# A change to a kernel

A Trainium2 kernel in raw Bass. Each change is traced through the code before it is run; then its result is given, and at the end why.

## The inputs

From the reference program:

~~~python
D_MODEL = 1024
BATCH = 1
SEQ = 256
DEPTH = 2
N_MIXERS = 4
D_FF = 2816
MEM_LEN = 256
X_HEADS = 4
X_HEAD_DIM = 128
X_WIDTH = X_HEADS * X_HEAD_DIM
POOL_WINDOWS = (2, 4, 8, 16)
POOL_GROUPS = len(POOL_WINDOWS)
POOL_GROUP_DIM = D_MODEL // POOL_GROUPS
DIFF_HEAD_DIM = 64
DIFF_HEADS = D_MODEL // (2 * DIFF_HEAD_DIM)
DIFF_QK = DIFF_HEADS * 2 * DIFF_HEAD_DIM
DIFF_V = DIFF_HEADS * 2 * DIFF_HEAD_DIM
Q_BLOCK = 128
MLSTM_HEADS = 4
MLSTM_HEAD_DIM = D_MODEL // MLSTM_HEADS
MLSTM_CONV = 4
MLSTM_CHUNK = 64
GLA_HEADS = 4
GLA_KEY_DIM = D_MODEL // 2 // GLA_HEADS
GLA_VALUE_DIM = D_MODEL // GLA_HEADS
GLA_GATE_RANK = 16
GLA_TAU = 16.0
GLA_CHUNK = 64
NORM_EPS = 1e-6
SUBLN_EPS = 1e-5
POOL_IN = D_MODEL + X_WIDTH
DIFF_IN = 2 * DIFF_QK + DIFF_V + X_WIDTH
MLSTM_IN = 4 * D_MODEL + 2 * MLSTM_HEADS + X_WIDTH
GLA_IN = 2 * GLA_HEADS * GLA_KEY_DIM + 2 * D_MODEL + GLA_GATE_RANK + X_WIDTH
MIX_OUT = D_MODEL + X_WIDTH
DEPTH_2 = 1
HEAD_DIM = 64
MOBA_HEADS = 8
def setup_inputs(seed=0):
    out = dict(first_inputs(seed))
    for name, value in second_inputs(seed + 1).items():
        if name != "x":
            out[name + "_2"] = value
    return out
def setup_inputs(seed=0):
    import zlib
    import numpy as np
    out = dict(_drawn_inputs(seed))
    spreads = {}
    factors = {'mem_norm_g': 6.435,
     'b_ada_2': 3.271,
     'norm_attn_2': 6.142,
     'norm_ffn_2': 6.134,
     'norm_final_2': 2.776}
    for name, (base, spread) in spreads.items():
        noise = np.random.default_rng([zlib.crc32(name.encode()), seed]).standard_normal(out[name].shape)
        drawn = base * np.exp(spread * noise) if base else spread * noise
        out[name] = __import__('jax').numpy.asarray(drawn.astype(out[name].dtype))
    for name, factor in factors.items():
        out[name] = (out[name] * factor).astype(out[name].dtype)
    return out
~~~

## The kernel

This version passes the check below. Parts that the changes do not touch are left out, as marked.

~~~python
import math
import concourse.bass as bass
from concourse import mybir
from contextlib import ExitStack
F32 = mybir.dt.float32
F32R = mybir.dt.float32r
I32 = mybir.dt.int32
U32 = mybir.dt.uint32
ALU = mybir.AluOpType
ACT = mybir.ActivationFunctionType
AX = mybir.AxisListType
D = 1024
T = 256
KT = D // 128
FF = 2816
FT = FF // 128
# ... lines 17 to 27 left out
def program(nc, a, out):
# ... lines 29 to 35 left out
    ident = sb("ident", [128, 128])
    ones = sb("ones", [128, 128])
    cols = sb("cols", [128, 104])
# ... lines 39 to 43 left out
    rstd = sb("rstd", [128, T])
# ... lines 45 to 47 left out
    M = sb("M", [128, 3072 + 8704])
    WR = sb("WR", [128, 2, 4096], F32, stage_a)
    WH = sb("WH", [128, 2, 2048], F32R, stage_a)
    WL = sb("WL", [128, 2, 2048], F32R, stage_a)
    hTh = sb("hTh", [128, KT, T], F32R, stage_a)
    hTl = sb("hTl", [128, KT, T], F32R, stage_a)
    actH = sb("actH", [128, FT, T], F32R, stage_a)
# ... lines 55 to 81 left out
    P = PA + [PX[:, i // 2, (i % 2) * 512:(i % 2) * 512 + 512] for i in range(4)]
# ... lines 83 to 85 left out
    def view(at, *shape):
        n = math.prod(shape)
        v = M[:, at:at + n]
        if len(shape) == 1:
            return v
        names = "abcd"[:len(shape)]
        return v.rearrange(f"p ({' '.join(names)}) -> p {' '.join(names)}",
                           **dict(zip(names[1:], shape[1:])))
# ... lines 94 to 99 left out
    MX = 3072
    xin, memin, memT = view(MX, 2, D), view(MX + 2048, 2, D), view(MX + 4096, KT, T)
    rows1 = view(MX + 6144, 128)
    rows2 = view(MX + 6272, 128)
# ... lines 104 to 114 stand in the diff
    xq1 = view(MX + 6144, 4, T)
    dist = view(MX + 7168, 128 + T)
    bias1 = view(MX + 7680, 2, 128 + T)
    otok = view(MX, 8, 2, 128)
# ... lines 119 to 131 left out
    rcol = small[:, 40:42]
# ... lines 133 to 153 left out
    hot = view(MX + 6144, 16, 16)
    gfin = view(MX + 6144, D)
    eidx = view(MX + 8192, 256).bitcast(I32)
    gate = view(MX + 8448, 2, 8, 16)
    gatec = view(MX + 8448, 256)
    G_NORM, G_MEM, G_POOL, G_ATT, G_FFN, G_C, G_FIN, G_DIFF = 0, 48, 56, 64, 72, 80, 88, 96
# ... lines 160 to 166 stand in the diff
        sk_landed sk_tr sk_ready htok_tr htok_ready htok_moved xtok_tr xtok_ready sk_scores s_ready gdiff_ready gexp_ready gate_ready
        index_ready dots_ready gelu_ready coef_ready diag_ready v_used g2_diag g2_tr g2_ready gfin_landed
        update_done sqs_ready rstd_made prod_ready rcol_tr rcol_ready m2_ready xf_ready fss_ready fstd_ready y_ready stored peer_free""".split()
    S = {n: sem(n) for n in names}
# ... lines 171 to 197 left out
    def add_rows(w, kts):
        for i in range(0, len(kts), 2):
            parts = [kview(w)[:, k:k + 2, :] for k in kts[i:i + 2]]
            chunks.append(("rows", len(parts), parts, None))
    phases = {}
    state = dict(U=0, C=0, E=4)
    def phase(name, add):
        c0 = len(chunks)
        add()
        n = sum(c[1] for c in chunks[c0:])
        phases[name] = dict(U=state["U"], C=c0, n=n, nc=len(chunks) - c0)
        state["U"] += n
    def cols_phase(name, w, starts, index=False):
        def add():
# ... lines 212 to 218 left out
    def ffn(i, f):
# ... lines 220 to 223 left out
        phase(f"up{i}{f}", up)
        phases[f"up{i}{f}"]["E"] = state["E"]
        state["E"] += phases[f"up{i}{f}"]["n"]
        phase(f"down{i}{f}", lambda: add_rows(a["ffn_w_down"][i, f], range(0, FT, 2)))
    ffn(0, 0)
# ... lines 229 to 241 stand in the diff
    DIFF_ORDER = "x0 x1 q0 k0 v0 q1 k1 q2 k2 v1 q3 k3 v2 v3".split()
    cols_phase("diff_in", a["diff_w_in"][0], [dict(q=0, k=1024, v=2048, x=3072)[o[0]] + 256 * int(o[1]) for o in DIFF_ORDER])
    phase("diff_out", lambda: add_rows(a["diff_w_out"][0], [8, 10, 0, 2, 4, 6]))
    ffn(1, 1)
# ... lines 246 to 262 left out
    ATT = dict(mem0=0, mem1=4, diff=8, moba=16, dsa=24)
    NORMS = dict(up00=(0, G_NORM, 0), mem=(1, G_MEM, 1), pool_in=(2, G_NORM + 8, 2), up01=(3, G_NORM + 16, 3),
                 up10=(4, G_NORM + 24, 4), diff_in=(5, G_NORM + 32, 5), up11=(6, G_NORM + 40, 6), final=(7, G_FIN, None),
                 in2=(8, None, 7), wq=(9, None, 8))
    def operands(name):
        if name == "pool_in":
# ... lines 269 to 275 stand in the diff
        return P[3] if name.startswith("up") else P[6]
    HN = dict(mem=0, in2=1, wq=2)
    LAM_INIT = 0.8 - 0.6 * math.exp(-0.3 * 1)
    diff_posted = {o: phases["diff_in"]["E"] + j + 1 for j, o in enumerate(DIFF_ORDER)}
    def heads_of(kind):
        if kind in ("mem0", "mem1"):
# ... lines 282 to 288 stand in the diff
    PAIRS = 8
    PAIR_SUM = [slice(0, 128), slice(128, W2)]
    def panels(a):
        return LB[:, a % 2].rearrange("p a b -> p (a b)")[:, 0:2 * W2].rearrange("p (c n) -> p c n", c=2)
# ... lines 293 to 301 left out
    def dest_in2(j):
        i, part = divmod(j - 2, 3)
        if part == 2:
            return hV[:, :, i * 256:i * 256 + 256]
# ... lines 306 to 312 stand in the diff
    OUT2_SLOTS = {5: 0, 6: 1, 7: 2}
    def rb(x):
        return 16 * (x % 2)
# ... lines 316 to 329 left out
    def _(sp):
# ... lines 331 to 338 left out
        for r, at, src, n in loads:
            sp.dma_start(r[at:at + n, :], src).then_inc(S["rows_landed"], 16)
        def load(c):
            kind, n, parts, special = chunks[c]
            if c >= 2:
                sp.wait_ge(S["lo_ready"], last_half[c - 2] + 1)
            for q, src in enumerate(parts):
                sp.dma_start(raw_dst_of(c % 2, kind, q), src).then_inc(raw_landed[c % 2], 16)
# ... lines 347 to 381 left out
    def _(pool):
        chain = Chain(pool, S["pool_chain"])
        pool.dma_start(rel_tabs, a["rel_bias_2"].unsqueeze(1).broadcast_to([16, 8, 32])).then_inc(S["rel_spread"], 16)
        chain(nc.gpsimd.memset(ident[:], 0.0))
        nc.gpsimd.affine_select(out=ident[:], in_=ident[:], compare_op=ALU.not_equal, fill=1.0, base=0,
                                pattern=[[-1, 128]], channel_multiplier=1).then_inc(S["iden_ready"], 1)
# ... lines 388 to 403 left out
        base = chain.n
        def ada_piece(dram, buf, steps, landed, sums):
            for q in range(4):
                pool.dma_start(adaW[:], dram(q)).then_inc(S["ada_landed"], 16)
                pool.wait_ge(S["ada_landed"], landed(q))
                nc.gpsimd.tensor_tensor(adaW[:], adaW[:], cb, ALU.mult).then_inc(S["pool_chain"], 1)
                pool.wait_ge(S["pool_chain"], steps(3 * q + 1))
                nc.gpsimd.tensor_tensor(adaW[:, 0:4], adaW[:, 0:4], adaW[:, 4:8], ALU.add).then_inc(S["pool_chain"], 1)
                pool.wait_ge(S["pool_chain"], steps(3 * q + 2))
                nc.gpsimd.tensor_tensor(adaW[:, 0:2], adaW[:, 0:2], adaW[:, 2:4], ALU.add).then_inc(S["pool_chain"], 1)
                pool.wait_ge(S["pool_chain"], steps(3 * q + 3))
                nc.gpsimd.tensor_tensor(adaS[:, buf, q * 128:q * 128 + 128], adaW[:, 0], adaW[:, 1], ALU.add)\
                    .then_inc(S["ada_sum"], 1)
                pool.wait_ge(S["ada_sum"], sums(q + 1))
        for n in range(2):
            ada_piece(lambda q: wada[:, :, n * 512 + q * 128:n * 512 + q * 128 + 128], n,
# ... lines 420 to 432 stand in the diff
                    i = 2 * first + m
                    pool.wait_ge(S["ada_done"], r * 2 + (i - 1))
                    nc.gpsimd.tensor_tensor(small[:, 61:62], ones[:, 0:1], ones[:, 0:1], ALU.add)
                    ada_piece(lambda q: wada[:, :, bass.ds(r * 1024 + (i * 512 + q * 128), 128)], m,
                              lambda k: r * 24 + (base + 12 * i + k), lambda q: r * 128 + (i * 64 + 16 * q + 16),
# ... lines 438 to 440 left out
        chain.n = base + 12 * 4
        for t, cols_of_t in enumerate(PAIR_SUM):
# ... lines 443 to 445 left out
            chain(nc.gpsimd.affine_select(out=dist[:, cols_of_t], in_=dist[:, cols_of_t], compare_op=ALU.is_ge, fill=-NEG,
                                          base=128 * t, pattern=keys, channel_multiplier=1))
# ... lines 448 to 452 left out
        for h in range(2, 8):
            pool.wait_ge(S["logits_ready"], ATT["diff"] + h - 1)
# ... lines 455 to 463 left out
        pool.wait_ge(S["o_ready"], ATT["moba"])
# ... lines 465 to 467 left out
        nc.gpsimd.affine_select(out=score[:], in_=score[:], compare_op=ALU.is_ge, fill=NEG, base=0,
                                pattern=[[128, 2], [-1, T]], channel_multiplier=1).then_inc(S["masked_ready"], 1)
# ... lines 470 to 483 left out
        def gather_u(n):
# ... lines 485 to 488 left out
            if n == EARLY:
                pool.wait_ge(S["half_used"], len(half_of))
# ... lines 491 to 495 left out
        nc.gpsimd.iota(iota16, pattern=[[1, 16]], base=0, channel_multiplier=0,
                       allow_small_or_imprecise_dtypes=True).then_inc(S["iota_ready"], 1)
# ... lines 498 to 503 left out
    def _(pe):
        mm = nc.tensor.matmul
        def product(o, wh, wl, xh, xl, first, last, skip=False):
            mm(o, wh, xh, start=first, stop=False, skip_group_check=skip)
            mm(o, wh, xl, start=False, stop=False, skip_group_check=skip)
            return mm(o, wl, xh, start=False, stop=last, skip_group_check=skip)
        def cols_half(U, u, E, e, wait_bank=True, pieces=None, between=None, name=None):
            xh, xl = operands(name)
            pe.wait_ge(S["lo_ready"], U + 1)
            if wait_bank:
                pe.wait_ge(S["bank_free"], E + 1 - banks(name))
# ... lines 515 to 517 left out
            for i, (b, k) in enumerate(order):
                if i == KT and between:
                    between()
                if pieces is not None and i % 4 == 0:
                    pe.wait_ge(S["hl_ready"], 4 * pieces + k // 2 + 1)
                c = k * 256 + b * 128
                last = product(P[bank0(name) + e][:, b * 256:b * 256 + 256], WH[:, u, c:c + 128], WL[:, u, c:c + 128],
                               xh[:, k], xl[:, k], k == 0 and (b == 0 or pieces is None), k == KT - 1, pieces is not None)
# ... lines 526 to 538 stand in the diff
            last.then_inc(S["half_used"], 1)
        def rows_half(U, kt0, first, last_half):
            pe.wait_ge(S["lo_ready"], U + 1)
            def one(kk, d):
                k, c = kt0 + kk, kk * 1024 + d * 128
                return product(P[d // 2][:, (d % 2) * 256:(d % 2) * 256 + 256], WH[:, U % 2, c:c + 128],
                               WL[:, U % 2, c:c + 128], actH[:, k], actL[:, k], first and kk == 0 and d % 2 == 0,
                               last_half and kk == 1, True)
            if last_half:
                for d in range(KT):
                    for kk in range(2):
                        last = one(kk, d)
                    if d % 2 and d < KT - 1:
                        last.then_inc(S["update_done"], 1)
            else:
                for kk in range(2):
                    for d in range(KT):
                        last = one(kk, d)
            last.then_inc(S["half_used"], 1)
        def ada(name, h):
            i = ADA.get((name, h))
            if i is None:
# ... lines 561 to 567 stand in the diff
            if name.startswith("down"):
                pe.wait_ge(S["bank_free"], phases["up" + name[4:]]["E"] + FT)
            for j in range(4):
                last = mm(bank[:, j:j + 1], adaS[:, i % 2, j * 128:j * 128 + 128], ones[:, 0:1], start=True, stop=True)
            last.then_inc(S["ada_done"], 1)
# ... lines 573 to 581 left out
        def split_ready(name):
            pe.wait_ge(S["hl_ready"], 4 * (NORMS[name][2] + 1))
        def first_halves(name):
            n, _, m = NORMS[name]
            U, E = phases[name]["U"], phases[name]["E"]
            def statistics():
# ... lines 588 to 590 left out
                mm(stat_bank(name)[:, 0:T], ones[:], NT[:, 0], start=True, stop=True).then_inc(S["ss_ready"], 1)
# ... lines 592 to 612 left out
        def attention(units, dense):
            def scores(x, before=None):
# ... lines 615 to 618 left out
                if x["diff"]:
                    pe.wait_ge(S["bank_free"], max(x["need"], x["need_k"]))
# ... lines 621 to 642 left out
                        last = nc.tensor.transpose(P[x["base"] + 2][:, s * T + t * 128:s * T + t * 128 + 128],
                                                   LB[:, a % 2, t, s * 128:s * 128 + 128], ident[:])
                last.then_inc(S["tr_done"], 1)
            def weighted(x):
# ... lines 647 to 650 left out
                if x["diff"]:
# ... lines 652 to 656 left out
                    mm(P[7][:, 128:256], pt[:, 256:384], v[:, 1], start=False, stop=True).then_inc(S["o_done"], 1)
# ... lines 658 to 671 left out
        def half(name, j):
            p = phases[name]
            if is_values(name, j):
                values_half(p["U"] + j, p["E"] + j, name)
            else:
                cols_half(p["U"] + j, (p["U"] + j) % 2, p["E"] + j, (p["E"] + j) % 2, name=name)
            ada(name, j)
# ... lines 679 to 693 left out
        nc.tensor.transpose(P[0][:, 128:176], rows2[0:48, :], ident[0:48, 0:48]).then_inc(S["cols_tr"], 1)
        def mem_transposes():
            pe.wait_ge(S["mem_landed"], 16)
            pe.wait_ge(S["x_ready"], 4)
            pe.wait_ge(S["cols_ready"], 1)
            pe.wait_ge(S["std_ready"], 1)
            rows_to_columns(memin, "mem_tr")
        def mem_statistics(v):
            if v == 4:
                pe.wait_ge(S["std_ready"], 1)
                pe.wait_ge(S["sqs_ready"], NORMS["mem"][2] + 1)
                pe.wait_ge(S["bank_free"], phases["up00"]["E"] + FT)
                mm(P[6][:, 0:T], ones[:], NT[:, 0], start=True, stop=True).then_inc(S["ss_ready"], 1)
# ... lines 707 to 710 left out
        for l in range(2):
            p = phases[f"kv{l}"]
            for j in range(2):
                U, E = p["U"] + j, p["E"] + j
                cols_half(U, U % 2, E, E % 2)
# ... lines 716 to 739 stand in the diff
            rows_half(p["U"] + v, 2 * v, False, v == 3)
            ada("pool_out", v)
        ffn(0, 1)
# ... lines 743 to 752 stand in the diff
            if v == 0:
                pe.wait_ge(S["bank_free"], phases["diff_in"]["E"] + 14)
                pe.wait_ge(S["mod_ready"], 10)
            if v >= 2:
                pe.wait_ge(S["on_lo"], v - 1)
            rows_half(phases["diff_out"]["U"] + v, 8 + 2 * v if v < 2 else 2 * v - 4, v == 0, v == 5)
        def subnorm(b):
            pe.wait_ge(S["on_ready"], b + 1)
            pe.wait_ge(*((S["logits_ready"], ATT["moba"]) if b == 0 else (S["o_ready"], ATT["moba"])))
# ... lines 762 to 780 left out
        pe.wait_ge(S["mod_ready"], 12)
        pe.wait_ge(S["std_ready"], NORMS["final"][0])
        for q in range(4):
            for i, (b, squares) in enumerate(((6, NT), (7, NT2))):
                pe.wait_ge(S["sq_ready"], 4 * NORMS["final"][0] + 2 * q + i + 1)
# ... lines 786 to 791 left out
        U, E = p["U"] + 1, p["E"] + 1
        u, o = U % 2, P[bank0("in2") + E % 2]
        pe.wait_ge(S["lo_ready"], U + 1)
        pe.wait_ge(S["bank_free"], E - 1)
# ... lines 796 to 798 left out
        for t in range(2):
            for k in range(KT):
                w = slice(k * 256 + 128, k * 256 + 132)
                xh, xl = hTh[:, k, t * 128:t * 128 + 128], hTl[:, k, t * 128:t * 128 + 128]
# ... lines 803 to 806 left out
        last.then_inc(S["half_used"], 1)
        half("in2", 2)
        pe.wait_ge(S["ik_sq"], 1)
        mm(P[6][:, 0:T], ones[:], relu2[:, 0], start=True, stop=True).then_inc(S["ik_ss"], 1)
# ... lines 811 to 843 left out
        def pair_weighted(i):
# ... lines 845 to 847 left out
            for c in range(2):
                r, h = slice(64 * c, 64 * c + 64), 2 * i + c
                mm(P[7][r, T:2 * T], hV[:, 0, h * 64:h * 64 + 64], PTP[:, a % 2, c * T:c * T + T], start=True, stop=False,
                   skip_group_check=True)
# ... lines 852 to 858 left out
        for i in range(PAIRS + 1):
            if i + 1 < PAIRS:
                pair_scores(i + 1)
            fill = IN2_SLOTS.get(i, [])
# ... lines 863 to 949 left out
    def _(act):
        copy = ACT.Copy
        def split(U):
            if U >= len(half_of):
                return
            c, h = half_of[U]
            kind = chunks[c][0]
            if U >= 2:
                act.wait_ge(S["half_used"], U - 1)
            act.wait_ge(raw_landed[c % 2], slot_loads[c])
            if kind == "group":
                nc.scalar.activation(WH[:, U % 2, 0:1024], WR[:, c % 2, h * 1024:h * 1024 + 1024], copy).then_inc(S["hi_ready"], 1)
            else:
                nc.scalar.activation(split_view(WH, U % 2, kind), raw(c % 2, kind, h), copy).then_inc(S["hi_ready"], 1)
# ... lines 964 to 968 left out
        def norm(name, src, ready, base, between=None):
# ... lines 970 to 983 left out
        def late_norm(name, base):
            n, gain, m = NORMS[name]
            xh = operands(name)[0]
# ... lines 987 to 1009 left out
        def ffn(i, f, base, first=None, between=None):
# ... lines 1011 to 1041 left out
        def attention(units, dense, late=lambda i: None):
# ... lines 1043 to 1064 left out
            def pt(x):
# ... lines 1066 to 1069 left out
                if x["diff"]:
                    nc.scalar.activation(PTS[:, a % 2].rearrange("p a b -> p (a b)")[:, 0:W2], P[6][:, 0:W2], copy).then_inc(S["pt_ready"], 1)
                    return
                nc.scalar.activation(PTS[:, a % 2].rearrange("p a b -> p (a b)"), P[x["base"] + 2][:], copy).then_inc(S["pt_ready"], 1)
            def result(x):
                a = x["a"]
                act.wait_ge(S["o_done"], a + 1)
                if x["diff"]:
                    h = x["head"]
                    nc.scalar.activation(otok[:, h].rearrange("p a b -> p (a b)"), P[7][:, 0:T], copy).then_inc(S["o_ready"], 1)
                    act.wait_ge(S["o_ready"], a + 1)
# ... lines 1081 to 1089 left out
                nc.scalar.activation(actH[r0:r1, x["tile"]], P[x["base"] + 3][r0:r1, 0:T], copy).then_inc(S["o_hi"], 1)
# ... lines 1091 to 1102 left out
        act.dma_start(lamw, a["diff_lambda"][0].partition_broadcast(128)).then_inc(S["lam_landed"], 16)
        act.wait_ge(S["const_ready"], 1)
        act.wait_ge(S["cols_ready"], 1)
        def silu_c():
            nc.scalar.activation(silc[:], cols[:, G_C:G_C + KT], ACT.Silu).then_inc(S["silc_ready"], 1)
        def mem_norm(v):
            if v == -1:
                for q in range(4):
                    act.wait_ge(S["mem_tr"], q + 1)
                    nc.scalar.activation(memT[:, 2 * q:2 * q + 2].rearrange("p a b -> p (a b)"), P[q][:], copy).then_inc(S["mem_in"], 1)
# ... lines 1113 to 1119 left out
            if v == 6:
                act.wait_ge(S["half_used"], phases["down00"]["U"])
                for q in range(4):
                    act.wait_ge(S["hn_ready"], 4 * HN["mem"] + q + 1)
                    nc.scalar.activation(hTh[:, 2 * q:2 * q + 2], NT[:, 2 * q:2 * q + 2], copy).then_inc(S["hh_ready"], 1)
        ffn(0, 0, 0, silu_c, mem_norm)
        act.wait_ge(S["hl_ready"], 8)
        late_norm("pool_in", X_AFTER["down00"] - 4)
        for v in range(8):
            split(phases["kv0"]["U"] + v + 2)
        p = phases["pool_in"]
# ... lines 1131 to 1154 stand in the diff
        ffn(0, 1, X_AFTER["pool_out"] - 4)
        ffn(1, 0, X_AFTER["down01"] - 4)
        act.wait_ge(S["lam_ready"], 1)
        nc.scalar.activation(small[:, 2:4], small[:, 0:2], ACT.Exp).then_inc(S["lam_exp"], 1)
        late_norm("diff_in", X_AFTER["down10"] - 4)
# ... lines 1160 to 1201 left out
        nc.scalar.activation(rstd2, rstd2, ACT.Sqrt, bias=eps[:, 0:1], scale=1.0 / D).then_inc(S["std_ready"], 1)
# ... lines 1203 to 1210 left out
        act.wait_ge(S["bank_free"], p["E"] + 2)
# ... lines 1212 to 1214 left out
        nc.scalar.activation(rstd[:], P[6][:, 0:T], ACT.Sqrt, bias=eps[:, 0:1], scale=1.0 / 128).then_inc(S["ik_std"], 1)
# ... lines 1216 to 1248 left out
        for i in range(PAIRS + 1):
# ... lines 1250 to 1253 left out
            fill = IN2_SLOTS.get(i, [])
# ... lines 1255 to 1341 left out
    def _(dve):
        chain = Chain(dve, S["dve_chain"])
        tt, ts, stt = nc.vector.tensor_tensor, nc.vector.tensor_scalar, nc.vector.scalar_tensor_tensor
        def split(U):
            if U >= len(half_of):
                return
            c, h = half_of[U]
            kind = chunks[c][0]
            dve.wait_ge(S["hi_ready"], U + 1)
            if kind == "group":
                tt(WL[:, U % 2, 0:1024], WR[:, c % 2, h * 1024:h * 1024 + 1024], WH[:, U % 2, 0:1024].bitcast(F32), ALU.subtract)\
                    .then_inc(S["lo_ready"], 1)
            else:
                tt(split_view(WL, U % 2, kind), raw(c % 2, kind, h), split_view(WH, U % 2, kind).bitcast(F32), ALU.subtract)\
                    .then_inc(S["lo_ready"], 1)
# ... lines 1357 to 1361 left out
        def norm(name, src, gain, shift=None):
# ... lines 1363 to 1388 left out
        def late_lo(name, q):
            _, gain, m = NORMS[name]
            xh, xl = operands(name)
# ... lines 1392 to 1395 left out
        def late_rstd(name):
            dve.wait_ge(S["std_ready"], NORMS[name][0] + 1)
            nc.vector.reciprocal(rstd[:], rstd[:]).then_inc(S["rstd_made"], 1)
            dve.wait_ge(S["rstd_made"], max(NORMS[name][2], 1))
        def post_scaled(U, E, dst, bank=4):
            dve.wait_ge(S["half_used"], U + 1)
            tt(dst, P[bank + E % 2][:].rearrange("p (a b) -> p a b", a=2), rstd[:].unsqueeze(1).broadcast_to([128, 2, T]), ALU.mult)\
                .then_inc(S["bank_free"], 1)
        def post_values(U, E, dst, bank=4):
            dve.wait_ge(S["half_used"], U + 1)
            for t in range(2):
                last = ts(dst[:, t], P[bank + E % 2][:, t * 256:t * 256 + 256], rcol[:, t:t + 1], None, ALU.mult)
            last.then_inc(S["bank_free"], 1)
        def post_copy(U, E, dst, bank=4):
            dve.wait_ge(S["half_used"], U + 1)
            nc.vector.tensor_copy(dst, P[bank + E % 2][:].rearrange("p (a b) -> p a b", a=2)).then_inc(S["bank_free"], 1)
# ... lines 1412 to 1422 left out
        def add_update(U, gain, after=None):
# ... lines 1424 to 1446 left out
        def ffn(i, f, after=None, between=None):
# ... lines 1448 to 1456 left out
            def product(e, s, j):
                dve.wait_ge(S["bank_free"], e + 1)
                dve.wait_ge(S["sil_ready"], s + 1)
                if j:
                    dve.wait_ge(S["act_lo"], s)
                tt(PRD[:, j % 2], SIL[:, j % 2], GUP[:, j % 2, 1], ALU.mult).then_inc(S["prod_ready"], 1)
# ... lines 1463 to 1500 left out
        def mix_lo(g):
            dve.wait_ge(S["mix_hi"], g + 1)
            tt(actL[:, 2 * g:2 * g + 2], ptmp[:, 2 * g:2 * g + 2], actH[:, 2 * g:2 * g + 2].bitcast(F32), ALU.subtract)\
                .then_inc(S["mix_lo"], 1)
# ... lines 1505 to 1551 left out
        def attention(units, dense):
            def logits(x):
# ... lines 1554 to 1557 left out
                if x["diff"]:
                    dve.wait_ge(S["bias_ready"], x["head"] + 1)
                    stt(panels(a), PX[:, 0].rearrange("p (c n) -> p c n", c=2)[:, :, 0:W2], 0.125,
                        bias1[:, x["head"] % 2].unsqueeze(1).broadcast_to([128, 2, W2]), ALU.mult, ALU.add).then_inc(S["logits_ready"], 1)
# ... lines 1562 to 1572 left out
            def rsums(x):
# ... lines 1574 to 1581 left out
                else:
                    nc.vector.reciprocal(st[:, rb(a) + 8:rb(a) + 10], st[:, rb(a) + 4:rb(a) + 6]).then_inc(S["rsum_ready"], 1)
# ... lines 1584 to 1589 left out
            def result(x):
# ... lines 1591 to 1594 left out
                tt(actL[r0:r1, x["tile"]], P[x["base"] + 3][r0:r1, 0:T], actH[r0:r1, x["tile"]].bitcast(F32), ALU.subtract)\
                    .then_inc(S["o_ready"], 1)
# ... lines 1597 to 1611 left out
        nc.vector.tensor_copy(badac[:], P[0][:, 128:176]).then_inc(S["bank_free"], 4)
        nc.vector.tensor_copy(cols[:, 0:97], P[0][:, 0:97]).then_inc(S["cols_ready"], 1)
        dve.wait_ge(S["cols_ready"], 1)
        late_lo("up00", 0)
        split(0)
        for q in range(1, 4):
            late_lo("up00", q)
        split(1)
        sum_squares("up00")
# ... lines 1621 to 1630 stand in the diff
                dve.wait_ge(S["std_ready"], NORMS["mem"][0] + 1)
                chain(nc.vector.reciprocal(rstd[:], rstd[:]))
                for k in range(KT):
                    last = stt(NT[:, k], memT[:, k], cols[:, G_MEM + k:G_MEM + k + 1], rstd[:], ALU.mult, ALU.mult)
                    if k % 2:
                        last.then_inc(S["hn_ready"], 1)
            if v == 7:
                for q in range(4):
                    dve.wait_ge(S["hh_ready"], 4 * NORMS["mem"][2] + q + 1)
                    tt(hTl[:, 2 * q:2 * q + 2], NT[:, 2 * q:2 * q + 2], hTh[:, 2 * q:2 * q + 2].bitcast(F32), ALU.subtract)\
                        .then_inc(S["hl_ready"], 1)
        ffn(0, 0, "pool_in", mem_norm)
        for l in range(2):
            p = phases[f"kv{l}"]
            for j in range(4):
# ... lines 1646 to 1696 stand in the diff
            if v < p["n"] - 2:
                split(p["U"] + v + 2)
            ada("pool_out", v)
        add_update(p["U"] + p["n"], 1.0, "up01")
        ffn(0, 1, "up10")
        dve.wait_ge(S["lam_landed"], 16)
        lw = lamw.rearrange("p (a b) n -> p a b n", a=2)
        chain(tt(lamp, lw[:, :, 0], lw[:, :, 1], ALU.mult))
        nc.vector.tensor_reduce(small[:, 0:2], lamp, AX.X, ALU.add).then_inc(S["lam_ready"], 1)
        ffn(1, 0, "diff_in")
        dve.wait_ge(S["lam_exp"], 1)
        chain(tt(small[:, 4:5], small[:, 3:4], small[:, 2:3], ALU.subtract))
        chain(ts(small[:, 5:6], small[:, 4:5], -LAM_INIT, None, ALU.add))
        chain(ts(cols[:, 97:98], cols[:, G_DIFF:G_DIFF + 1], 1.0 - LAM_INIT, None, ALU.mult))
        p = phases["diff_in"]
        def half_diff(j):
            p = phases["diff_in"]
            if j == 0:
# ... lines 1715 to 1725 stand in the diff
                split(p["U"] + j + 2)
        for j in range(4):
            half_diff(j)
        def subnorm_scale(b):
# ... lines 1730 to 1734 left out
            tt(o, o, s.unsqueeze(2).broadcast_to([128, 8, 128]), ALU.mult).then_inc(S["on_ready"], 1)
        def subnorm_lo(b):
            for r, bank in enumerate(SUB_BANKS[b]):
                h = 4 * b + 2 * r
                dve.wait_ge(S["on_hi"], h // 2 + 1)
                stt(actL[:, h:h + 2].rearrange("p a b -> p (a b)"), P[bank][:], cols[:, 97:98],
                    actH[:, h:h + 2].rearrange("p a b -> p (a b)").bitcast(F32), ALU.mult, ALU.subtract).then_inc(S["on_lo"], 1)
# ... lines 1742 to 1759 left out
        dve.wait_ge(S["std_ready"], NORMS["final"][0] + 1)
        chain(nc.vector.reciprocal(rstd[:], rstd[:]))
        dve.wait_ge(S["ss_ready"], NORMS["in2"][0] + 1)
        chain(tt(rstd2, P[7][:, 0:T], rstd[:], ALU.mult))
        tt(rstd2, rstd2, rstd[:], ALU.mult).then_inc(S["m2_ready"], 1)
        dve.wait_ge(S["mod_ready"], 12)
# ... lines 1766 to 1769 left out
        dve.wait_ge(S["std_ready"], NORMS["in2"][0] + 1)
# ... lines 1771 to 1776 left out
        for q in range(4):
            dve.wait_ge(S["hh_ready"], 4 * NORMS["in2"][2] + q + 1)
            for k in (2 * q, 2 * q + 1):
                last = stt(hTl[:, k], NT[:, k], modc[:, k:k + 1], hTh[:, k].bitcast(F32), ALU.add, ALU.subtract)
            last.then_inc(S["hl_ready"], 1)
# ... lines 1782 to 1849 left out
        for i in range(PAIRS + 1):
# ... lines 1851 to 1857 left out
            fill = IN2_SLOTS.get(i, [])
# ... lines 1859 to 1961 left out
~~~

## The check

Each version is built for the chip and then run in the instruction-level simulator with its race detector on. The run must end, and the outputs must be finite and agree with the reference within bounds. A version can fail by a data race, a semaphore race, a deadlock, NaN or inf, wrong values, a read of memory that it has not written, or a refusal by the build. The simulator fills memory that was never written with NaN and refuses most reads of bytes that still belong to an earlier tile.

## Change 1, to the kernel above

~~~diff
--- before.py
+++ after.py
@@ -104,11 +104,9 @@
     relr = view(MX + 6400, 512)
     relz = view(MX + 6912, 512)
     reltab = view(MX + 7424, 32)
-    PADW = T + 16
-    uT = view(MX, KT, PADW)
-    wa = view(MX + 2176, 2, PADW)
-    wb = view(MX + 2720, 2, PADW)
-    inv = view(MX + 3264, 4, T)
+    uV = view(MX, 2, D)
+    band = view(MX + 2176, 4, T + 128)
+    inv = view(MX + 7456, 4, T)
     xq0 = view(MX + 4288, 4, T)
     ptmp = view(MX + 5312, KT, T)
     dQ, dK, dV = view(MX, 8, T), view(MX + 2048, 8, T), view(MX + 4096, 2, D)
@@ -160,7 +158,7 @@
     names = """x_landed mem_landed rows_landed rel_spread rel_landed rel_stored iden_ready const_ready x_tr x_in mem_tr mem_in
         cols_tr cols_ready silc_ready hi_ready lo_ready half_used bank_free sq_ready ss_ready std_ready
         hn_ready hh_ready hl_ready sil_ready act_hi act_lo x_ready dve_chain pool_chain ada_landed ada_sum
-        ada_done mod_ready gmod_ready lam_landed lam_ready lam_exp neglam_ready inv_ready pad_ready pooled_ready pool_hi pool_lo
+        ada_done mod_ready gmod_ready lam_landed lam_ready lam_exp neglam_ready inv_ready pad_ready band_ready band_done pool_hi pool_lo
         group_done mix_hi mix_lo score_done logits_ready neg_max exp_done rsum_ready prob_ready
         diffp_ready tr_done pt_ready o_done o_hi o_ready bias_ready dist_ready osq_ready oss_ready ostd_ready
         on_ready on_hi on_lo ik_sq ik_ss ik_std ik_ready idx_products idx_relu idx_summed masked_ready iota_ready pen_ready bias_landed
@@ -229,13 +227,13 @@
     cols_phase("kv0", a["mem_w_kv"][0], range(0, 1024, 256))
     cols_phase("kv1", a["mem_w_kv"][1], range(0, 1024, 256))
     cols_phase("pool_in", a["pool_w_in"][0], [1024, 1280, 0, 256, 512, 768])
-    phase("pool_outx", lambda: add_rows(a["pool_w_out"][0], [8, 10]))
     def pool_group():
         w = a["pool_w_group"][0].rearrange("g (c p) n -> p (g c) n", p=128)
         chunks.append(("group", 2, [w[:, 4 * q:4 * q + 4, :] for q in range(2)], None))
     phase("group", pool_group)
     phases["group"]["E"] = state["E"]
     state["E"] += 4
+    phase("pool_outx", lambda: add_rows(a["pool_w_out"][0], [8, 10]))
     phase("pool_out", lambda: add_rows(a["pool_w_out"][0], [0, 2, 4, 6]))
     ffn(0, 1)
     ffn(1, 0)
@@ -269,7 +267,7 @@
             return actH[:, 12:12 + KT], actL[:, 12:12 + KT]
         return hTh, hTl
     def bank0(name):
-        return 0 if name in ("in2", "diff_in") else 4
+        return 0 if name in ("in2", "diff_in", "pool_in") else 4
     def banks(name):
         return 4 if name and name.startswith("up") else 2
     def stat_bank(name):
@@ -282,7 +280,7 @@
             l = int(kind[3])
             xq = xq1 if l else xq0
             return [dict(a=ATT[kind] + h, qk=[(xq[:, h], memK[:, l, h])], v=lambda s, h=h: memV[:, l, s, h * 128:h * 128 + 128],
-                         scale=128.0 ** -0.5, base=4 * l, rows=(0, 128), tile=8 + h, diff=False) for h in range(4)]
+                         scale=128.0 ** -0.5, base=4, rows=(0, 128), tile=8 + h, diff=False) for h in range(4)]
         if kind == "diff":
             return [dict(a=ATT[kind] + h, base=4, diff=True, head=h, need=diff_posted["q%d" % (h // 2)] if h % 2 == 0 else 0,
                          need_k=diff_posted["k%d" % (h // 2)], need_v=diff_posted["v%d" % (h // 2)]) for h in range(8)]
@@ -306,7 +304,7 @@
         return (hQ, hK)[part][:, 2 * i:2 * i + 2]
     def is_values(name, j):
         return DIFF_ORDER[j][0] == "v" if name == "diff_in" else name == "in2" and j >= 2 and (j - 2) % 3 == 2
-    POOL_SLOTS = {i: 2 + i for i in range(4)}
+    POOL_SLOTS = {i: 3 + i for i in range(3)}
     DIFF_SLOTS = {i: 4 + i for i in range(10)}
     SUB_BANKS = [(4, 5), (6, 7)]
     IN2_SLOTS = {0: [5, 6], 1: [7, 8], 2: [9, 10], 3: [11, 12], 4: [13]}
@@ -420,13 +418,30 @@
                       lambda k: base + n * 12 + k, lambda q: n * 64 + 16 * q + 16, lambda k: 4 * n + k)
         pool.dma_start(rel_rows.rearrange("h (r q n) -> (h r) q n", q=16, n=512), relr.unsqueeze(1).broadcast_to([128, 16, 512])).then_inc(S["rel_stored"], 16)
         pool.wait_ge(S["rel_stored"], 16)
-        pool.wait_ge(S["hl_ready"], 8)
-        pool.wait_ge(S["cols_ready"], 1)
-        nc.gpsimd.memset(uT[:, :, 0:16], 0.0)
-        nc.gpsimd.memset(wa[:, :, 0:16], 0.0)
-        nc.gpsimd.memset(wb[:, :, 0:16], 0.0)
+        chain.n += 24
         nc.gpsimd.iota(inv[:], pattern=[[0, 4], [1, T]], base=1, channel_multiplier=0,
                        allow_small_or_imprecise_dtypes=True).then_inc(S["pad_ready"], 1)
+        pool.wait_ge(S["mem_tr"], 4)
+        chain(nc.gpsimd.memset(band[:], 1.0))
+        parts = [slice(0, T), slice(T, T + 128)]
+        for c in parts:
+            n = c.stop - c.start
+            last = nc.gpsimd.affine_select(out=band[:, :, c], in_=band[:, :, c], compare_op=ALU.is_ge, fill=0.0, base=0,
+                                           pattern=[[0, 4], [1, n]], channel_multiplier=-1)
+        chain(last)
+        for g in range(4):
+            for c in parts:
+                n = c.stop - c.start
+                last = nc.gpsimd.affine_select(out=band[:, g, c], in_=band[:, g, c], compare_op=ALU.is_ge, fill=0.0,
+                                               base=(2 << g) - 1, pattern=[[-1, n]], channel_multiplier=1)
+        chain(last)
+        pool.wait_ge(S["inv_ready"], 4)
+        nc.gpsimd.tensor_tensor(band[:, :, 0:T], band[:, :, 0:T], inv[:], ALU.mult)
+        chain(nc.gpsimd.tensor_tensor(band[:, :, T:T + 128], band[:, :, T:T + 128], inv[:, :, 128:T], ALU.mult))
+        for c in (slice(0, 128), parts[1]):
+            nc.gpsimd.tensor_tensor(band[:, :, c], band[:, :, c], ident[:].unsqueeze(1).broadcast_to([128, 4, 128]), ALU.subtract)\
+                .then_inc(S["band_ready"], 1)
+        base = chain.n - 24
         def ada_pairs(first, n):
             with pool.Fori(0, n) as r:
                 for m in range(2):
@@ -526,13 +541,14 @@
             last.then_inc(S["half_used"], 1)
         def values_half(U, E, name=None):
             u, e = U % 2, bank0(name) - 4 + E % 2
+            ah, al = operands(name)
             pe.wait_ge(S["lo_ready"], U + 1)
             pe.wait_ge(S["bank_free"], E - 1)
             for t in range(2):
                 o = P[4 + e][:, t * 256:t * 256 + 256]
                 for k in range(KT):
                     w = slice(k * 256, k * 256 + 256)
-                    xh, xl = hTh[:, k, t * 128:t * 128 + 128], hTl[:, k, t * 128:t * 128 + 128]
+                    xh, xl = ah[:, k, t * 128:t * 128 + 128], al[:, k, t * 128:t * 128 + 128]
                     mm(o, xh, WH[:, u, w], start=(k == 0), stop=False)
                     mm(o, xh, WL[:, u, w], start=False, stop=False)
                     last = mm(o, xl, WH[:, u, w], start=False, stop=(k == KT - 1))
@@ -561,7 +577,7 @@
                 return
             pe.wait_ge(S["ada_sum"], 4 * i + 4)
             if i == 8:
-                pe.wait_ge(S["rcol_ready"], 1)
+                pe.wait_ge(S["rcol_ready"], 2)
             if i:
                 pe.wait_ge(S["mod_ready"], i)
             bank = P[2] if name == "diff_in" else P[7]
@@ -716,24 +732,52 @@
             for j in range(2, 4):
                 values_half(p["U"] + j, p["E"] + j)
         first_halves("pool_in")
-        pe.wait_ge(S["bank_free"], phases["pool_in"]["E"] + 2)
-        attention(heads_of("mem0"), lambda i: half("pool_in", POOL_SLOTS[i]) if i in POOL_SLOTS else None)
-        p = phases["pool_outx"]
-        pe.wait_ge(S["o_ready"], 4)
-        for v in range(2):
-            rows_half(p["U"] + v, 8 + 2 * v, v == 0, False)
-        p = phases["group"]
-        pe.wait_ge(S["pool_lo"], 4)
-        for g in range(4):
-            U, E = p["U"] + g // 2, p["E"] + g
+        p, pg = phases["pool_in"], phases["group"]
+        values_half(p["U"] + 2, p["E"] + 2, "pool_in")
+        def rstd_columns(n):
+            pe.wait_ge(S["rstd_made"], NORMS["pool_in" if n == 0 else "diff_in"][2])
+            for t in range(2):
+                last = nc.tensor.transpose(P[2][:, t * 128:t * 128 + 128], rstd[:, t * 128:t * 128 + 128], ident[:])
+            last.then_inc(S["rcol_tr"], 1)
+        rstd_columns(0)
+        pe.wait_ge(S["bank_free"], p["E"] + 2)
+        def windows(g):
+            pe.wait_ge(S["bank_free"], p["E"] + 3 + g)
+            if g == 0:
+                pe.wait_ge(S["band_ready"], 2)
+                pe.wait_ge(S["rcol_ready"], 1)
+            if g >= 2:
+                pe.wait_ge(S["pool_lo"], g - 1)
+            for b in range(2):
+                c, o = slice(g * 256 + b * 128, g * 256 + b * 128 + 128), P[2 + g % 2]
+                mm(o[:, b * T:b * T + T], uV[:, 0, c], band[:, g, 0:T], start=True, stop=False, skip_group_check=True)
+                last = mm(o[:, b * T + 128:b * T + T], uV[:, 1, c], band[:, g, T:T + 128], start=False, stop=True, skip_group_check=True)
+            last.then_inc(S["band_done"], 1)
+        def mix(g):
+            U, E = pg["U"] + g // 2, pg["E"] + g
+            pe.wait_ge(S["pool_lo"], g + 1)
             pe.wait_ge(S["lo_ready"], U + 1)
             pe.wait_ge(S["bank_free"], E - 1)
             for b in range(2):
                 for c in range(2):
                     w = ((g % 2) * 2 + c) * 256 + b * 128
-                    last = product(P[4 + E % 2][:, b * 256:b * 256 + 256], WH[:, U % 2, w:w + 128], WL[:, U % 2, w:w + 128],
+                    last = product(P[E % 2][:, b * 256:b * 256 + 256], WH[:, U % 2, w:w + 128], WL[:, U % 2, w:w + 128],
                                    hTh[:, 2 * g + c], hTl[:, 2 * g + c], c == 0, c == 1)
             last.then_inc(S["group_done" if g % 2 == 0 else "half_used"], 1)
+        def dense_pool(i):
+            if i in POOL_SLOTS:
+                values_half(p["U"] + POOL_SLOTS[i], p["E"] + POOL_SLOTS[i], "pool_in")
+            if i < 4:
+                windows(i)
+            if i >= 3:
+                mix(2 * i - 6)
+                mix(2 * i - 5)
+        attention(heads_of("mem0"), dense_pool)
+        p = phases["pool_outx"]
+        pe.wait_ge(S["bank_free"], pg["E"] + 4)
+        for v in range(2):
+            pe.wait_ge(S["o_ready"], 2 * v + 2)
+            rows_half(p["U"] + v, 8 + 2 * v, v == 0, False)
         p = phases["pool_out"]
         for v in range(4):
             pe.wait_ge(S["mix_lo"], v + 1)
@@ -743,10 +787,7 @@
         ffn(1, 0)
         first_halves("diff_in")
         half("diff_in", 2)
-        pe.wait_ge(S["rstd_made"], NORMS["diff_in"][2])
-        for t in range(2):
-            last = nc.tensor.transpose(P[2][:, t * 128:t * 128 + 128], rstd[:, t * 128:t * 128 + 128], ident[:])
-        last.then_inc(S["rcol_tr"], 1)
+        rstd_columns(1)
         half("diff_in", 3)
         pe.wait_ge(S["bank_free"], diff_posted["x1"])
         def out_half(v):
@@ -1131,24 +1172,26 @@
         split(p["U"] + 2)
         late_std("pool_in")
         split(p["U"] + 3)
+        split(p["U"] + 4)
+        def pooled_hi(g):
+            act.wait_ge(S["band_done"], g + 1)
+            nc.scalar.activation(hTh[:, 2 * g:2 * g + 2].rearrange("p a b -> p (a b)"), P[2 + g % 2][:], copy).then_inc(S["pool_hi"], 1)
+        def mixed_hi(g):
+            act.wait_ge(S["bank_free"], phases["group"]["E"] + g + 1)
+            nc.scalar.activation(actH[:, 2 * g:2 * g + 2], ptmp[:, 2 * g:2 * g + 2], copy).then_inc(S["mix_hi"], 1)
         def dense_pool(i):
             if i in POOL_SLOTS:
                 split(phases["pool_in"]["U"] + POOL_SLOTS[i] + 2)
+            if i < 4:
+                pooled_hi(i)
+            if i >= 3:
+                split(phases["group"]["U"] + i - 1)
+                mixed_hi(2 * i - 6)
+                mixed_hi(2 * i - 5)
         attention(heads_of("mem0"), dense_pool)
-        act.wait_ge(S["half_used"], p["U"] + 6)
-        for g in range(4):
-            act.wait_ge(S["pooled_ready"], g + 1)
-            nc.scalar.activation(hTh[:, 2 * g:2 * g + 2], ptmp[:, 2 * g:2 * g + 2], copy).then_inc(S["pool_hi"], 1)
         p = phases["pool_outx"]
         for v in range(p["n"]):
             split(p["U"] + v + 2)
-        p = phases["group"]
-        for j in range(2):
-            for g in (2 * j, 2 * j + 1):
-                if g % 2:
-                    split(p["U"] + j + 2)
-                act.wait_ge(S["bank_free"], p["E"] + g + 1)
-                nc.scalar.activation(actH[:, 2 * g:2 * g + 2], ptmp[:, 2 * g:2 * g + 2], copy).then_inc(S["mix_hi"], 1)
         p = phases["pool_out"]
         for v in range(p["n"] - 1):
             split(p["U"] + v + 2)
@@ -1621,10 +1664,11 @@
         def window_counts(v):
             if v == 0:
                 dve.wait_ge(S["pad_ready"], 1)
-            if v < 4:
-                chain(nc.vector.tensor_scalar_min(inv[:, v], inv[:, v], float(2 << v)))
-                chain(nc.vector.reciprocal(inv[:, v], inv[:, v]))
+            chain(nc.vector.tensor_scalar_min(inv[:, v], inv[:, v], float(2 << v)))
+            nc.vector.reciprocal(inv[:, v], inv[:, v]).then_inc(S["inv_ready"], 1)
         def mem_norm(v):
+            if v in (2, 3, 4, 8):
+                window_counts({2: 0, 3: 1, 4: 2, 8: 3}[v])
             if v == 1:
                 sum_squares("mem")
             if v == 5:
@@ -1646,51 +1690,57 @@
                 dst = memK[:, l, 2 * j:2 * j + 2] if j < 2 else memV[:, l, :, (j - 2) * 256:(j - 2) * 256 + 256]
                 post_copy(p["U"] + j, p["E"] + j, dst)
                 split(p["U"] + j + 2)
-                if l:
-                    window_counts(j)
         p = phases["pool_in"]
+        split(p["U"] + 2)
+        late_rstd("pool_in")
         for j in range(2):
-            split(p["U"] + j + 2)
-            if j == 0:
-                late_rstd("pool_in")
-            post_scaled(p["U"] + j, p["E"] + j, xq0[:, 2 * j:2 * j + 2])
-        def dense_pool(i):
-            if i not in POOL_SLOTS:
-                return
-            p, j, g = phases["pool_in"], POOL_SLOTS[i], i
-            split(p["U"] + j + 2)
-            post_scaled(p["U"] + j, p["E"] + j, uT[:, 2 * g:2 * g + 2, 16:])
-            dve.wait_ge(S["bank_free"], p["E"] + j + 1)
-            src, w = uT[:, 2 * g:2 * g + 2], 1
-            for s in range(g + 1):
-                dst = wa if s % 2 == 0 else wb
-                chain(tt(dst[:, :, 16:], src[:, :, 16:], src[:, :, 16 - w:PADW - w], ALU.add))
-                src, w = dst, 2 * w
-            iv = inv[:, g].unsqueeze(1).broadcast_to([128, 2, T])
-            pg = ptmp[:, 2 * g:2 * g + 2]
-            chain(tt(pg, src[:, :, 16:], iv, ALU.mult))
-            tt(pg, pg, uT[:, 2 * g:2 * g + 2, 16:], ALU.subtract).then_inc(S["pooled_ready"], 1)
-        attention(heads_of("mem0"), dense_pool)
-        for g in range(4):
+            post_scaled(p["U"] + j, p["E"] + j, xq0[:, 2 * j:2 * j + 2], bank0("pool_in"))
+        split(p["U"] + 3)
+        def rstd_columns(n):
+            dve.wait_ge(S["rcol_tr"], n + 1)
+            for t in range(2):
+                last = nc.vector.tensor_copy(rcol[:, t:t + 1], P[2][:, t * 128:t * 128 + 1])
+            last.then_inc(S["rcol_ready"], 1)
+            dve.wait_ge(S["rcol_ready"], n + 1)
+        def half_pool(j):
+            g = j - 2
+            post_values(p["U"] + j, p["E"] + j, uV[:, :, g * 256:g * 256 + 256], bank0("pool_in"))
+        def pooled_lo(g):
             dve.wait_ge(S["pool_hi"], g + 1)
-            tt(hTl[:, 2 * g:2 * g + 2], ptmp[:, 2 * g:2 * g + 2], hTh[:, 2 * g:2 * g + 2].bitcast(F32), ALU.subtract)\
-                .then_inc(S["pool_lo"], 1)
-        p = phases["pool_outx"]
-        for v in range(p["n"]):
-            split(p["U"] + v + 2)
-        p = phases["group"]
-        for g in range(4):
+            tt(hTl[:, 2 * g:2 * g + 2].rearrange("p a b -> p (a b)"), P[2 + g % 2][:],
+               hTh[:, 2 * g:2 * g + 2].rearrange("p a b -> p (a b)").bitcast(F32), ALU.subtract).then_inc(S["pool_lo"], 1)
+        def mixed(g):
+            pg = phases["group"]
             if g % 2:
-                split(p["U"] + g // 2 + 2)
-                dve.wait_ge(S["half_used"], p["U"] + g // 2 + 1)
+                dve.wait_ge(S["half_used"], pg["U"] + g // 2 + 1)
             else:
                 dve.wait_ge(S["group_done"], g // 2 + 1)
             for b in range(2):
                 k = 2 * g + b
-                last = ts(ptmp[:, k], P[4 + (p["E"] + g) % 2][:, b * T:b * T + T], cols[:, G_POOL + k:G_POOL + k + 1], None, ALU.mult)
+                last = ts(ptmp[:, k], P[(pg["E"] + g) % 2][:, b * T:b * T + T], cols[:, G_POOL + k:G_POOL + k + 1], None, ALU.mult)
             last.then_inc(S["bank_free"], 1)
-            if g:
-                mix_lo(g - 1)
+        rstd_columns(0)
+        half_pool(2)
+        split(p["U"] + 4)
+        def dense_pool(i):
+            if i in POOL_SLOTS:
+                half_pool(POOL_SLOTS[i])
+            if i < 4:
+                pooled_lo(i)
+            if i in POOL_SLOTS:
+                split(phases["pool_in"]["U"] + POOL_SLOTS[i] + 2)
+            if i >= 3:
+                g = 2 * i - 6
+                mixed(g)
+                mixed(g + 1)
+                split(phases["group"]["U"] + i - 1)
+                mix_lo(g)
+                if i == 3:
+                    mix_lo(g + 1)
+        attention(heads_of("mem0"), dense_pool)
+        p = phases["pool_outx"]
+        for v in range(p["n"]):
+            split(p["U"] + v + 2)
         mix_lo(3)
         p = phases["pool_out"]
         for v in range(p["n"] - 1):
@@ -1715,11 +1765,7 @@
                 split(p["U"] + 2)
                 late_rstd("diff_in")
             if j == 4:
-                dve.wait_ge(S["rcol_tr"], 1)
-                for t in range(2):
-                    last = nc.vector.tensor_copy(rcol[:, t:t + 1], P[2][:, t * 128:t * 128 + 1])
-                last.then_inc(S["rcol_ready"], 1)
-                dve.wait_ge(S["rcol_ready"], 1)
+                rstd_columns(1)
             (post_values if is_values("diff_in", j) else post_scaled)(p["U"] + j, p["E"] + j, dest_diff(j), bank0("diff_in"))
             ada("diff_in", j)
             if j:
~~~

### Trace

1. Hunks in order.
- Views: `uT`, `wa`, `wb` go. New `uV` is MX+0..2048, `band` MX+2176..3712, `inv` moves to MX+7456..8480.
- Semaphores: `pooled_ready` out, `band_ready` and `band_done` in.
- Phases: `group` now precedes `pool_outx`.
- `bank0("pool_in")` becomes 0; mem0 `base` becomes 4; `POOL_SLOTS` becomes {0:3, 1:4, 2:5}.
- Pool: builds `band`, shifts `chain.n` and `base`.
- PE: `values_half` takes `operands(name)`; `rcol_ready` 2 for ada 8; `rstd_columns`, `windows`, `mix`, `dense_pool`.
- ACT: `pooled_hi`, `mixed_hi`, new split order.
- DVE: `window_counts` moves into `mem_norm`; `half_pool`, `pooled_lo`, `mixed`.

2. Memory. Does `band` land on live bytes? It overlaps `memin` (MX+2048..4096). `pool.wait_ge(S["mem_tr"], 4)` follows the transposes that read `memin`; `memT` starts at 4096. `uV` lies on `xin`, consumed in the opening. `inv` starts where `reltab` ends (7424+32=7456). `ptmp` ends at 7360 and `xq0` is 4288..5312, so neither meets `inv`. `dist` (7168..7552) and `bias1` meet `inv`, but Pool reads `inv` for the last time before its chained `dist` work. The views of lines 119 to 131 and 133 to 153 are left out, so a tenant there (such as `lamw`) cannot be excluded by print.

3. Pool chain. Two `ada_piece` calls each do 4 trips with 3 increments, 24 in all; `chain.n += 24` makes the next chain wait count true. Four chain calls follow (memset, two groups of selects, multiply). `base = chain.n - 24` is old base + 4. The pairs start at `base+12*2+k` = old base+28+k, which matches the 28 increments already made. `chain.n = base + 12 * 4` agrees with four pieces.

4. Are unsignalled selects visible to the next step? Only `last` is chained. The Trainium skill's PSUM page states that GpSimd's queue is strict FIFO, and its GPSIMD page that core k serves the same 16 partitions of every instruction and that completion means the data has landed. Each select reads and writes the same partitions, so no core depends on another. The final two subtracts touch disjoint columns and each signals, giving `band_ready` 2.

5. Band values. First select: t - s >= 0 for columns 0..255 with s=p, and for the second part (t-128)-p >= 0. Second: (2<<g)-1+s-t >= 0, so t-s <= w-1, windows 2, 4, 8, 16. Multiplying by 1/min(t+1, w), with `inv[:, :, 128:T]` for the second part, gives the mean. Identity is subtracted at columns 0..127 and T..T+127: the two diagonals. The result is mean minus u, as the removed code formed.

6. `inv` timing. DVE waits `pad_ready` at v=2; the iota no longer sits behind `hl_ready` 8, so that wait has no visible cycle. `inv_ready` reaches 4 at v=8; `add_rows(..., range(0, FT, 2))` gives down00 11 halves, so v=8 exists if `between` runs per half (its loop is left out). Could the ada pairs be starved? Pool was formerly held until `hl_ready` 8, at v=7; now until v=8, one step later. The `ADA` table is left out; no printed line puts a third ada in down00 before that.

7. First pool_in halves. E counts: up00 4..25, kv 26..33, pool_in 34..39, group 40..43. Half 0 uses P[0], half 1 P[1]. Do down00 readers still hold P[0..3]? The DVE update precedes the kv posts in DVE order, and PE waits for `bank_free` 33. Half 2 goes through `values_half`: e = 0-4+0, so P[0], after `bank_free` 35, the post of half 0. It reads actH 12..19 via `operands`, as it must. `rstd_columns(0)` writes P[2] after `rstd_made` 2: up00 and pool_in make two. DVE copies `rcol` after `rcol_tr` 1, then posts half 2. The second call uses n=1 throughout, and ada 8 now waits 2, so P[2] there is protected.

8. PSUM accumulation in `windows`: both halves b share a bank and each starts with `start=True`. The skill's PSUM page says `first_mm` clears the bits of the whole bank, not data. For b=0 the first matmul writes 0..255 and the second adds into 128..255 before b=1 starts. b=1 then fills 256..511. No open group is lost. The operands are F32 in SBUF, the same type as the `ones`/`NT` matmuls.

9. Loop by hand, U0 = pool_in U. i=0: PE half 3 (P[1], `bank_free` 36), windows(0) on P[2] after `bank_free` 37, `band_ready`, `rcol_ready`. ACT splits U0+5, then copies hi; DVE posts half 3, subtracts lo, splits U0+5. i=2: half 5 needs split U0+5 (i=0); windows(2) reuses P[2] after `pool_lo` 1, hence after both readers. i=3: windows(3) after `bank_free` 40 and `pool_lo` 2; mix(0) on P[0] after `bank_free` 39, mix(1) on P[1] after 40. ACT split U0+8 needs `half_used` U0+7, given by mix(1). i=4: mix(2), mix(3) wait `bank_free` 41, 42 and `pool_lo` 3, 4, all from DVE trips 2 and 3.

10. Split order on both engines: U0+2, 3, 4, then 5, 6, 7, then 8, 9, then 10, 11 after attention. No index is missed or doubled, provided `attention` calls dense with 0..4; its loop is left out. With a trip 5, `mix(4)` would never be satisfied. `PAIRS + 1` elsewhere and the two `i >= 3` trips suggest five.

11. Is the tighter coupling a cycle? PE dense(i) needs DVE dense(i-1), which needs PE and ACT dense(i-1) only. Within trip 3, DVE `split` needs ACT `split`, which needs PE mix(1), and ACT `mixed_hi` needs DVE `mixed`, issued before that split. No loop appears.

12. mem0 at base 4 uses P[6] for transposes and P[7] for results. P[4] and P[5] were read by the kv posts before `bank_free` 36. P[6] held the pool_in statistics, read before `late_rstd`, hence before that same count. P[7] next serves ada in pool_out, after `o_ready` 4.

13. pool_outx writes P[0..3]. `bank_free` 44 frees P[0], P[1]; P[2], P[3] are covered by `pool_lo` 4, which mix(3) awaited. `o_ready` 2 covers tiles 8 and 9, then 4 covers 10 and 11. `mix_lo(3)` comes after DVE splits that need only pool_outx halves, so no cycle.

14. Overwriting hTh with pooled values: kv matmuls precede windows on PE, and `band_done` gates ACT. mixed writes ptmp over `relr`/`relz`; `rel_stored` precedes `band_ready`, so that is ordered.

15. Weighing. No printed line yields a fault. The remaining risks are unprinted: the dense trip count, the ADA slots and hidden views under `inv`. The riskiest new access is the reuse of P[2]/P[3] by `windows`, closed by `pe.wait_ge(S["pool_lo"], g - 1)`. The forecast is a pass.

Verdict before the run: it passes the check (chance of passing: 77 in 100).

### Result

The version passed the check. It also gave the right result on a Trainium2 chip.

## Why change 1 passed

A near version failed with a data race:

~~~text
RaceCondition: Single-core race (core 0)
READ(M) without proper synchronization with prior op WRITE(M) which is Pool instruction #82, but this READ is only synchronized with Pool instructions through #79.
Prior Instruction I-552 :  PL Memset wait:S[mem_tr]>=4 out=[dt.float32@M_set+5248:[[11776, 128], [1, 1536]]] mode=Const constant=1065353216  update:S[pool_chain]++1
Current Instruction I-554 :  PL TensorScalarAffineSelect wait:S[pool_chain]>=4 out=[dt.float32@M_set+5248:[[11776, 128], [384, 4], [1, 256]]] in=[R[Pool_zero], dt.float32@M_set+5248:[[11776, 128], [384, 4], [1, 256]]] base=0 pattern=[[0, 4], [1, 256]] channel_multiplier=-1 compare_op=AluOpType.is_ge fill_value=nan 
~~~

From that version to this one:

~~~diff
--- before.py
+++ after.py
@@ -419,4 +419,5 @@
         pool.dma_start(rel_rows.rearrange("h (r q n) -> (h r) q n", q=16, n=512), relr.unsqueeze(1).broadcast_to([128, 16, 512])).then_inc(S["rel_stored"], 16)
         pool.wait_ge(S["rel_stored"], 16)
+        chain.n += 24
         nc.gpsimd.iota(inv[:], pattern=[[0, 4], [1, T]], base=1, channel_multiplier=0,
                        allow_small_or_imprecise_dtypes=True).then_inc(S["pad_ready"], 1)
@@ -441,4 +442,5 @@
             nc.gpsimd.tensor_tensor(band[:, :, c], band[:, :, c], ident[:].unsqueeze(1).broadcast_to([128, 4, 128]), ALU.subtract)\
                 .then_inc(S["band_ready"], 1)
+        base = chain.n - 24
         def ada_pairs(first, n):
             with pool.Fori(0, n) as r:
~~~

The easiest place to break was Pool's semaphore count. Two unrolled `ada_piece` calls raise `pool_chain` directly, four trips of three increments each, so 24 increments that `chain.n` does not record. The new `band` work then uses `chain(...)`, whose wait is taken from `chain.n`. `chain.n += 24` makes that wait reach past the ada increments to the memset itself.

The near version lacks this line and `base = chain.n - 24`. Its message shows the `affine_select` (I-554) waiting `S[pool_chain]>=4`, a value the ada pieces had long passed, while the memset I-552, whose output it reads, is Pool instruction #82 and the read is synchronized only through #79. So the select read `band` with no wait ordering it after the memset.

With 24 added, that wait becomes 28. `base = chain.n - 24` then moves the later ada waits up by the four new chain steps: `base + 12 * i + k` at i=2 starts from the old base plus 28. The near version lacks this too, but its message does not reach that point; a failure there is not run.

Rule, from code and message: a wait meant to cover an instruction's increment must count every increment on its semaphore up to and including that one.

The pass was also obtained on a chip.

The trace in hindsight. Step 3 decided it: 24 uncounted increments, four chain calls, and `base` shifted by four all recount correctly, and the near run confirms the first.

Step 14's "mixed writes ptmp over `relr`/`relz`" is true but loose: `ptmp` covers MX+5312..7360; `relr` is 6400..6912 and `relz` 6912..7424, so all of `relr` is overwritten and only the last 64 columns of `relz` are untouched. The ordering conclusion stands.

Steps 2, 6, 9 and 10 leaned on left-out lines: hidden views, the `ADA` table, the `between` loop and the dense trip count. The pass settles those doubts for this program. The selects of step 4 that do not wait on each other touch disjoint parts of `band`; the pass shows the simulator and chip run accepted them.

To carry over. When chained work is inserted after code that raises the same semaphore directly, recount the increments the chain's counter has missed, and rebase every later wait computed from that counter.
